# A change to a kernel

A Trainium2 kernel in Tile for eight cores. Each change is traced through the code before it is run; then its result is given, and at the end why.

## The inputs

From the reference program:

~~~python
D_MODEL = 1024
BATCH = 1
SEQ = 512
DEPTH = 1
RWKV_WIDTH = 512
HEAD_DIM = 64
N_HEADS = RWKV_WIDTH // HEAD_DIM
CONV_WIDTH = D_MODEL - RWKV_WIDTH
CONV_KERNEL = 31
CONV_PAD = CONV_KERNEL // 2
DECAY_LORA = 64
ICLR_LORA = 64
GATE_LORA = 160
N_DIR = 2
D_FF = 2816
LN_EPS = 1e-5
GN_EPS = 64e-5
NORM_EPS = 1e-12
DEEPNORM_ALPHA = (2.0 * DEPTH) ** 0.25
DEEPNORM_BETA = (8.0 * DEPTH) ** -0.25
SHIFT_COLS = 3 * RWKV_WIDTH + N_DIR * DECAY_LORA + N_DIR * ICLR_LORA + GATE_LORA
IN_COLS = SHIFT_COLS + 2 * CONV_WIDTH
RWKV_SPLITS = (RWKV_WIDTH, 2 * RWKV_WIDTH, 3 * RWKV_WIDTH,
               3 * RWKV_WIDTH + N_DIR * DECAY_LORA,
               3 * RWKV_WIDTH + N_DIR * DECAY_LORA + N_DIR * ICLR_LORA)
kernel_name = "hybrid_rwkv7_conformer_conv_deepnorm_encoder"
~~~

The reference program's inputs, by name, type and shape, before any split over the cores:

~~~text
x: bfloat16 [1, 512, 1024]
ffn1_w_in: bfloat16 [1, 1024, 5632]
ffn1_w_out: bfloat16 [1, 2816, 1024]
w_in: bfloat16 [1, 1024, 2976]
mu_prev: bfloat16 [1, 1952]
mu_next: bfloat16 [1, 1952]
w0: bfloat16 [1, 2, 512]
w2: bfloat16 [1, 2, 64, 512]
a0: bfloat16 [1, 2, 512]
a2: bfloat16 [1, 2, 64, 512]
g2: bfloat16 [1, 160, 512]
k_k: bfloat16 [1, 512]
k_a: bfloat16 [1, 512]
r_k: bfloat16 [1, 8, 64]
lnx_g: bfloat16 [1, 512]
lnx_b: bfloat16 [1, 512]
conv_dw: bfloat16 [1, 31, 512]
conv_b: bfloat16 [1, 512]
conv_ln_g: bfloat16 [1, 512]
conv_ln_b: bfloat16 [1, 512]
w_out: bfloat16 [1, 1024, 1024]
ffn2_w_in: bfloat16 [1, 1024, 5632]
ffn2_w_out: bfloat16 [1, 2816, 1024]
ln1_g: bfloat16 [1, 1024]
ln1_b: bfloat16 [1, 1024]
ln2_g: bfloat16 [1, 1024]
ln2_b: bfloat16 [1, 1024]
ln3_g: bfloat16 [1, 1024]
ln3_b: bfloat16 [1, 1024]
~~~

## The kernel

This version passes the check below. Parts that the changes do not touch are left out, as marked.

~~~python
import math
import concourse.bass as bass
from concourse import mybir, masks
F32 = mybir.dt.float32
BF = mybir.dt.bfloat16
I32 = mybir.dt.int32
ACT = mybir.ActivationFunctionType
OP = mybir.AluOpType
GROUP = [list(range(8))]
CORES = ("core_a", "core_b", "hbm")
ALPHA = 2.0 ** 0.25
S = math.exp(-0.5)
HID = (128, 128, 96)
def input_shard_spec():
    return {
# ... lines 16 to 19 left out
        "w2": (None, None, None, CORES),
# ... lines 21 to 23 left out
        "k_a": (None, CORES),
        "r_k": (None, CORES, None),
        "lnx_g": (None, CORES),
        "lnx_b": (None, CORES),
# ... lines 28 to 47 stand in the diff
        if self.wps is None:
            self.wps = self.psum.tile([128, 512], F32, name="warm", tag="warm", bufs=1)
# ... lines 50 to 60 stand in the diff
        self.ident = self.sb([128, 128], BF, "ident")
        masks.make_identity(nc, self.ident[:])
        self.it = self.sb([128, 2, 64], I32, "iota")
        g.iota(self.it[:, 0, :], pattern=[[1, 64]], base=0, channel_multiplier=0)
# ... lines 65 to 69 left out
        self.E = self.sb([128, 2, 64], BF, "E")
        v.tensor_tensor(
            self.E[:], self.ident[:, 0:64].unsqueeze(1).broadcast_to([128, 2, 64]),
            self.ident[:, 64:128].unsqueeze(1).broadcast_to([128, 2, 64]), OP.add)
        self.cen = self.sb([128, 64], BF, "cen")
        v.tensor_scalar(self.cen[:], self.E[:, 0, :], -1.0 / 64.0, None, OP.add)
        self.nE = self.sb([128, 64], BF, "nE")
        v.tensor_scalar(self.nE[:], self.E[:, 0, :], -1.0, None, OP.mult)
        self.bd1, self.bd64, self.bd512 = (self.sb([128, 128], BF, n) for n in ("bd1", "bd64", "bd512"))
# ... lines 79 to 82 left out
        self.onerow = self.sb([1, 128], BF, "onerow")
        v.memset(self.onerow[:], 1.0)
    def wkv_consts(self):
        v = self.nc.vector
        t, p = self.it[:, 0, :], self.it[:, 1, :]
        x = self.sb([128, 2, 64], I32, "xor")
        v.tensor_scalar(p, p, 63, None, OP.bitwise_and)
        v.tensor_tensor(x[:, 0, :], t, p, OP.bitwise_xor)
        v.tensor_tensor(x[:, 1, :], t, p, OP.subtract)
        tri = {}
        for nm, op in (("up_s", OP.is_gt), ("up_i", OP.is_ge), ("lo_s", OP.is_lt), ("lo_i", OP.is_le)):
            tri[nm] = self.sb([128, 64], BF, nm)
            v.tensor_scalar(tri[nm][:], x[:, 1, :], 0, None, op)
        self.tri = ((tri["up_i"], tri["up_s"], tri["lo_s"]), (tri["lo_i"], tri["lo_s"], tri["up_s"]))
        self.mpos, self.mneg = self.sb([128, 2, 64], BF, "mpos"), self.sb([128, 2, 64], BF, "mneg")
        self.mrev = self.sb([128, 64], BF, "mrev")
        for sl, a, i, b in ((slice(0, 64), "up_s", "up_i", "lo_s"), (slice(64, 128), "lo_s", "lo_i", "up_s")):
            v.tensor_copy(self.mpos[sl, 0, :], tri[a][sl])
            v.tensor_copy(self.mpos[sl, 1, :], tri[i][sl])
            v.tensor_scalar(self.mrev[sl], tri[b][sl], -1.0, None, OP.mult)
        v.tensor_scalar(self.mneg[:], self.mpos[:], -1.0, None, OP.mult)
        self.lvl = []
        for l in range(6):
            off = self.sb([128, 64], BF, "off%d" % l)
            xs = self.sb([128, 64], I32, "xsh", tag="xsh", bufs=2)
            v.tensor_scalar(xs[:], x[:, 0, :], l, None, OP.arith_shift_right)
            v.tensor_scalar(off[:], xs[:], 1, None, OP.is_equal)
            self.lvl.append(off)
        self.m2 = self.sb([128, 64], BF, "m2")
        v.tensor_tensor(self.m2[:], self.lvl[0][:], self.mrev[:], OP.mult)
    def load_ffn(self, which, split):
        nc, pid = self.nc, self.pid
        wi = self.ins["ffn%d_w_in" % which]
        wo = self.ins["ffn%d_w_out" % which]
        w = self.sb([128, 8, 2, 352], BF, "wup", tag="wup")
        d = self.sb([128, 3, 1024], BF, "wdn", tag="wdn")
        kk = 8 // split
        for q in range(split):
            yield
            for g in range(2):
                nc.sync.dma_start(
                    out=w[:, q * kk:(q + 1) * kk, g, :],
                    in_=wi[0, q * kk * 128:(q + 1) * kk * 128, bass.ds(pid * 352 + 2816 * g, 352)].rearrange("(k p) f -> p k f", p=128))
        yield
        nc.sync.dma_start(out=d[:, 0:2, :], in_=wo[0, 0:256, :].rearrange("(k p) f -> p k f", p=128))
        nc.sync.dma_start(out=d[0:96, 2, :], in_=wo[0, 256:352, :])
        yield w, d
    def load_params(self):
        nc, ins, pid = self.nc, self.ins, self.pid
        P = self.sb([128, 128], BF, "P")
# ... lines 133 to 147 left out
        for nm, src in (("mpl", "mu_prev"), ("mnl", "mu_next")):
# ... lines 149 to 162 left out
        self.w0row = self.sb([1, 128], BF, "w0row")
        nc.gpsimd.dma_start(out=self.w0row[:], in_=ins["w0"][0].rearrange("d c -> (d c)").unsqueeze(0))
        self.P = P
    def load_params_dyn(self):
        r = self.row["mp_r"]
        for i, nm in enumerate(("mu_prev", "mu_next")):
            src = self.ins[nm][0, bass.ds(self.pid * 64, 1088)].rearrange("(j c) -> j c", c=64)[0:17:8]
            self.nc.sync.dma_start(out=self.P[r + 3 * i:r + 3 * i + 3, :].rearrange("p (a b) -> p a b", a=2),
                                   in_=src.unsqueeze(1).broadcast_to([3, 2, 64]))
    def params_transpose(self):
        self.lab = "prm"
        nc = self.nc
        pt = self.ps([128, 1024], BF)
        nc.tensor.transpose(pt[:, 0:128], self.P[:], self.ident[:])
        self.prm = self.sb([128, 128], F32, "prm")
        nc.vector.tensor_copy(self.prm[:], pt[:, 0:128])
    def col(self, name, i=0, sl=slice(0, 128)):
        r = self.row[name] + i
# ... lines 181 to 187 stand in the diff
        v.tensor_tensor(c[:], pair[:, :, 0], pair[:, :, 1], OP.add)
        v.tensor_scalar(c[:], c[:], -1.0, 1.0, OP.mult, OP.add)
        v.tensor_copy(c[64:128, :], pair[64:128, :, 0])
        self.sh1 = self.sb([128, 3, 128], BF, "sh1")
        self.sh2 = self.sb([64, 3, 128], BF, "sh2")
        ef = self.E[:].rearrange("p a b -> p (a b)")
# ... lines 194 to 196 left out
        cl = self.sb([128, 4], F32, "cl")
        a, b = self.row["mpl"], self.row["mnl"]
        v.tensor_tensor(cl[:], self.prm[:, a:a + 4], self.prm[:, b:b + 4], OP.add)
        v.tensor_scalar(cl[:], cl[:], -1.0, 1.0, OP.mult, OP.add)
        lcol = lambda w, j: (cl[:, j:j + 1], self.prm[:, a + j:a + j + 1], self.prm[:, b + j:b + j + 1])[w]
        self.dl = {}
        for j in (0, 2):
            t = self.sb([128, 3, 128], BF, "dl")
# ... lines 205 to 210 left out
        self.dl[3] = t
        self.a2s = self.sb([128, 3, 128], BF, "a2s")
        for w in range(3):
            v.tensor_scalar(self.a2s[:, w, :], self.a2bd[:], lcol(w, 1), None, OP.mult)
# ... lines 215 to 217 left out
        self.dwd = self.sb([128, 16, 64], BF, "dwd")
        self.hdw = hdw = self.sb([128, 16], F32, "hdw")
        r = self.row["dw"]
        v.tensor_scalar(hdw[:], self.prm[:, r:r + 16], 0.5, None, OP.mult)
        self.nkk = self.sb([128, 1], F32, "nkkc")
        v.tensor_scalar(self.nkk[:], self.col("k_k"), -1.0, None, OP.mult)
        self.hka = self.sb([128, 2], F32, "hka")
        v.tensor_scalar(self.hka[:, 0:1], self.col("k_a"), 0.5, None, OP.mult)
        v.tensor_scalar(self.hka[:, 1:2], self.col("k_a"), -0.5, 1.0, OP.mult, OP.add)
        self.ha0 = self.sb([128, 1], F32, "ha0")
        v.tensor_scalar(self.ha0[:], self.col("a0"), 0.5, None, OP.mult)
# ... lines 229 to 236 stand in the diff
        self.wl = self.sb([128, 8, 416], BF, "wl")
        nc.sync.dma_start(out=self.wl[:], in_=wi[0, :, 1536:1952].rearrange("(k p) f -> p k f", p=128))
        self.wm = self.sb([128, 8, 5, 2, 64], BF, "wm")
        for j, base in enumerate((0, 512, 1024, 1952, 2464)):
# ... lines 241 to 244 left out
        self.w2bd = self.sb([128, 128], BF, "w2bd")
        self.a2bd = self.sb([128, 128], BF, "a2bd")
        nc.vector.memset(self.w2bd[:], 0.0)
        nc.vector.memset(self.a2bd[:], 0.0)
        for d in range(2):
            sl = slice(64 * d, 64 * d + 64)
# ... lines 251 to 256 left out
    def after(self, dma, anchor):
        self.tc.add_manual_dep(dma.ins, anchor.ins.name,
                               mybir.DependencyInfo(mybir.DependencyClass.Sync, mybir.DependencyReason.DATA), reason="pace")
    def load_wout(self, anchor):
        self.wo = self.sb([128, 16, 1024], BF, "wo")
        src = self.ins["w_out"][0].rearrange("(r c) f -> c r f", c=64)
        for t in (1, 0):
            for h in range(2):
                for q in range(2):
                    r0 = t * 8 + q * 4
                    d = self.nc.sync.dma_start(out=self.wo[64 * h:64 * h + 64, r0:r0 + 4, :], in_=src[:, r0:r0 + 4, :])
                    self.after(d, anchor)
    def up_tile_bank(self):
        self.lab = "up"
        return self.ps([128, 2, 256], F32, tag="up", bufs=3)
# ... lines 272 to 281 left out
        self.lab = "dn"
# ... lines 283 to 291 left out
    def bcast(self, pairs):
        tc = self.tc
        with tc.collective(replica_groups=GROUP, shared_outs=[d for d, _, _ in pairs], sems=len(pairs)) as cc:
            incs = [cc.remote_dma_broadcast_einops(d, s, remote_sem=sem, **kw) for (d, s, kw), sem in zip(pairs, cc.sems)]
            for (d, _, _), sem, inc in zip(pairs, cc.sems, incs):
# ... lines 297 to 300 left out
        self.lab = "sum"
# ... lines 302 to 311 left out
    def stats(self, zz, n):
        self.lab = "st"
        st = self.ps([128, 2, n])
# ... lines 315 to 326 left out
    def newton(self, var, n, parts=128, floor=1e-12):
        v = self.nc.vector
        if parts == 128:
            v.tensor_scalar(var[:], var[:], floor, None, OP.max)
        y = self.sb([parts, n], F32, "rs")
        t = self.sb([parts, n], F32, "rt")
        v.tensor_scalar(y[:].bitcast(I32), var[:].bitcast(I32), -0.5, 0x5F3759DF, OP.mult, OP.add)
        for _ in range(2):
            v.tensor_tensor(t[:], y[:], y[:], OP.mult)
            v.scalar_tensor_tensor(t[:], var[:], -0.5, t[:], OP.mult, OP.mult)
            v.scalar_tensor_tensor(y[:], t[:], 1.5, y[:], OP.add, OP.mult)
        return y
    def gain_tiles(self, ln, half=False):
        g = self.nc.gpsimd
        out = []
        for nm in ("_g", "_b"):
            t = self.sb([128, 8, 32], BF, ln + nm)
            r = self.row[ln + nm]
            src = self.prm[:, r:r + 8].unsqueeze(2).broadcast_to([128, 8, 32])
            if half:
                g.tensor_scalar(t[:], src, 0.5, None, OP.mult)
            else:
                g.tensor_copy(t[:], src)
            out.append(t)
        return out
    def norm(self, zz, st, n, gains, out):
        v = self.nc.vector
        rs = self.rstd(st, n, 1e-5)
        zc = self.sb([128, 8, n], BF, "zc", tag="zc%d" % n, bufs=1 + (n == 32))
        v.tensor_tensor(zc[:], zz[:, :, 0, :], st[:, 0, :].unsqueeze(1).broadcast_to([128, 8, n]), OP.subtract)
        G, B = gains
# ... lines 358 to 362 left out
    def run(self):
        tc = self.tc
        E = mybir.EngineType
        with tc.manual_schedule(engines={E.PE, E.Activation, E.DVE, E.SP}):
            self.body()
    def body(self):
        nc, ins, tc = self.nc, self.ins, self.tc
# ... lines 370 to 379 left out
        ld = self.load_ffn(1, 4)
# ... lines 381 to 386 left out
        w1, d1 = next(ld)
# ... lines 388 to 410 left out
        h0, h1 = (self.sb([128, 3, 256], BF, "hT", tag="hT", bufs=2) for _ in range(2))
        for j in range(3):
            self.swiglu(banks[j], h0, j)
        def up1(j, xk, w, h):
            b = self.up_tile_bank()
            for k in range(8):
                self.up_mm(b, w, j, k, xk(k))
            self.swiglu(b, h, j)
        x1k = lambda k: xT[1][:, k, :]
        up1(0, x1k, w1, h1)
        send = [self.sb([128, 8, 8, 32], BF, "send", tag="send", bufs=2) for _ in range(2)]
        recv = [self.sb([128, 8, 256], BF, "recv", tag="recv", bufs=2) for _ in range(2)]
# ... lines 423 to 435 stand in the diff
        for m in range(8):
            nc.tensor.transpose(tp[:, 64 * m:64 * m + 64], xo_tok[:, 128 * m:128 * m + 128], self.ident[0:64, 0:64])
        nc.scalar.copy(x_own[:].rearrange("p m h f -> p (m h f)"), tp[:, 0:512])
        self.x1 = [self.sb([128, 8, 32], BF, "x1") for _ in range(2)]
        self.x1a = [self.sb([128, 8, 8, 32], BF, "x1a", tag="xa", bufs=2) for _ in range(2)]
        lraw = [self.sb([128, 4, 32], BF, "lraw") for _ in range(2)]
        lall = [self.sb([128, 8, 4, 32], BF, "lall", tag="lall", bufs=2) for _ in range(2)]
        rep = dict(repeat="R p f -> S p R f")
# ... lines 444 to 448 left out
        def ln1_tail(h, zz):
            st = self.stats(zz, 32)
            self.norm(zz, st, 32, self.gains[1], [self.x1[h][:]])
        def ln1_lora(h):
            lp = self.ps([128, 4, 32])
            for j, n in enumerate((128, 128, 128, 32)):
# ... lines 455 to 458 left out
            return [(fl3(self.x1a[h]), fl2(self.x1[h]), rep), (fl3(lall[h]), fl2(lraw[h]), rep)]
        nc.gpsimd.memset(lraw[0][:, 3, :], 0.0)
        nc.gpsimd.memset(lraw[1][:, 3, :], 0.0)
        self.mixer_buffers()
        self.chunk_tiles()
        zz = ln1_head(0)
        self.down(h1, d1, send[1], range(2), "aa")
# ... lines 466 to 536 stand in the diff
        self.warm(3)
        st = []
        for h in range(2):
            st.append(self.stats(zz[h], 32))
            self.warm(1)
        for h in range(2):
            self.norm(zz[h], st[h], 32, self.gains[2], [x2[h][:]])
        nc.scalar.preload_act_table(ACT.Silu)
        self.bcast([(fl3(x2a[h]), fl2(x2[h]), rep) for h in range(2)])
        self.warm(15)
        send = [self.sb([128, 8, 8, 32], BF, "send", tag="send", bufs=2) for _ in range(2)]
        recv = [self.sb([128, 8, 256], BF, "recv", tag="recv", bufs=2) for _ in range(2)]
        hh = [self.sb([128, 3, 256], BF, "hT", tag="hT", bufs=2) for _ in range(2)]
# ... lines 550 to 560 left out
        def ln3_norm(h, zz):
            st = self.stats(zz, 32)
# ... lines 563 to 573 left out
        def store(h):
            o = self.outs[0][0]
            for a in range(4):
                eng = (nc.sync, nc.scalar)[a % 2]
# ... lines 578 to 595 left out
    th = None
    def mixer_buffers(self):
        g = self.nc.gpsimd
        self.raw = [self.sb([128, 516], BF, "raw") for _ in range(3)]
# ... lines 600 to 605 left out
        self.lora = self.sb([128, 4, 516], BF, "lora")
        g.memset(self.lora[:, :, 0:1], 0.0)
        g.memset(self.lora[:, :, 513:516], 0.0)
    def project(self, h, js):
        self.lab = "pj"
        nc = self.nc
        if 4 in js:
            self.th = self.sb([128, 256], BF, "th")
        th = self.th
        for j in js:
            p = self.ps([128, 256])
            for k in range(8):
                self.anchor = self.mm(p[:], self.wm[:, k, j, :, :].rearrange("p a c -> p (a c)"), self.x1a[h][:, :, k, :],
# ... lines 619 to 633 stand in the diff
        p = self.ps([128, 512])
        self.mm(p[:], self.sh1[:, j, :], self.raw[j][:, 1:513], start=True, stop=False)
        self.mm(p[:], self.sh2[:, j, :], self.raw[j][0:64, 2:514], start=False, stop=True)
        return p
    def lshift(self, j, n, mats):
        p = self.ps([128, 512])
        for w, off in enumerate((1, 0, 2)):
            self.mm(p[0:n], mats[0:n, w, :], self.lora[0:n, j, off:off + 512], start=(w == 0), stop=(w == 2))
        return p
    def chunk_tiles(self):
        sb = self.sb
        self.GR = ((0, 192), (192, 512))
        self.SUB = ((0, 1, 2), (3, 4, 5), (6, 7))
        self.vt = [sb([128, len(ns), 64], BF, "vt") for ns in self.SUB]
        self.XS = [sb([128, 64], BF, "XS") for _ in range(8)]
        g = self.nc.gpsimd
        g.memset(self.XS[0][0:64], 0.0)
        g.memset(self.XS[7][64:128], 0.0)
        self.rkd = sb([128, 512], BF, "rkd")
        self.vb = [sb([128, b - a], BF, "vb") for a, b in self.GR]
# ... lines 654 to 759 stand in the diff
            p = self.ps([128, 512])
            for i, off in enumerate((1, 0, 2)):
                self.mm(p[0:n], self.dl[j][0:n, i, :], self.lora[0:n, j, off:off + 512], start=(i == 0), stop=(i == 2))
            s.activation(gd[0:n, half, :], p[0:n], ACT.Tanh, scale=0.5)
            v.tensor_scalar(gd[0:n, half, :], gd[0:n, half, :], 1.0, None, OP.add)
        yield
        gp = self.ps([128, 256])
        for h in range(2):
            self.mm(gp[D[h]], self.g2h[:, 0, :], gd[:, 0, 256 * h:256 * h + 256], start=True, stop=False)
            self.mm(gp[D[h]], self.g2h[0:32, 1, :], gd[0:32, 1, 256 * h:256 * h + 256], start=False, stop=True)
        s.copy(self.gate[:], gp[:])
        yield
# ... lines 772 to 778 stand in the diff
            self.mm(bp[D[h]], self.rkb[:], self.rkd[:, 256 * h:256 * h + 256])
        v.tensor_tensor(self.bon[:], bp[:], self.vfull[:], OP.mult)
        v.tensor_scalar(self.bon[:], self.bon[:], self.col("lnx_b"), None, OP.add)
        v.tensor_tensor(self.bon[:], self.bon[:], self.gate[:], OP.mult)
        v.tensor_scalar(self.gate[:], self.gate[:], self.col("lnx_g"), None, OP.mult)
# ... lines 784 to 792 stand in the diff
                    self.mm(cp[D[h]], self.dwd[:, j, :], self.u[:, 256 * h + 2 * j:256 * h + 2 * j + 256], start=(j == 0), stop=(j == 15))
            yield
# ... lines 795 to 804 stand in the diff
        N = len(ns)
        ar = gr["ar"]
        o = ns[0] - gr["c0"] // 64
        ch = lambda t, d, i: t[D[d], 64 * (o + i):64 * (o + i) + 64]
        E0 = self.E[:, 0, :]
        bN = lambda t: t.unsqueeze(1).broadcast_to([128, N, 64])
        bufs = dict(M=2, MT=2, T=2, lt=5)
        def t64(name):
            if name in bufs:
                return sb([128, N, 64], BF, name, tag="%s_%d" % (name, si), bufs=bufs[name])[:]
            return sb([128, N, 64], BF, name)[:]
        pairs = [(i, d) for i in range(N) for d in range(2)]
        ab, ak = sb([128, N, 2, 64], BF, "ab"), sb([128, N, 2, 64], BF, "ak")
        f2 = lambda ap: ap.rearrange("p a t -> p (a t)")
        for dst, src, msk in ((ab, gr["be"], self.mneg), (ak, gr["kap"], self.mpos)):
# ... lines 820 to 824 left out
            if dst is ab:
# ... lines 826 to 828 left out
                M, MT = t64("M"), t64("MT")
# ... lines 830 to 839 left out
        bt, kt, vt = t64("bt"), t64("kt"), self.vt[si]
# ... lines 841 to 857 left out
        for l in range(1, 6):
# ... lines 859 to 865 left out
            if l < 5:
# ... lines 867 to 871 left out
                M = M2
# ... lines 873 to 878 left out
            MT = MT2
            yield
        for _ in sd:
            pass
        MX = sb([128, N, 2, 64], BF, "MX")
# ... lines 884 to 889 left out
        for d, off in ((0, 63), (1, 0)):
# ... lines 891 to 896 left out
        GT, H, R = t64("GT"), t64("H"), t64("R")
        v.tensor_tensor(GT, p[:], dW, OP.add)
        p = self.ps([128, N, 64])
        for i, d in pairs:
            self.mm(p[D[d], i, :], bt[D[d], i, :], MX[D[d], i, 1, :], start=True, stop=False)
            self.mm(p[D[d], i, :], kt[D[d], i, :], vt[D[d], i, :], start=False, stop=True)
        s.copy(H, p[:])
        p = self.ps([128, N, 64])
        for i, d in pairs:
            self.mm(p[D[d], i, :], MX[D[d], i, 0, :], ab[D[d], i, 1, :])
        v.tensor_tensor(R, p[:], ar[:, o:o + N, 1, :], OP.add)
        for i, n in enumerate(ns):
            self.ab[n], self.ak[n], self.MX[n] = ab[:, i, 1, :], ak[:, i, 1, :], MX[:, i, 1, :]
            self.GT[n], self.H[n], self.R[n] = GT[:, i, :], H[:, i, :], R[:, i, :]
        yield
# ... lines 912 to 946 stand in the diff
        yf = Y[:].rearrange("p n t -> p (n t)")
        s.activation(y2[:], yf, ACT.Square)
        v.tensor_tensor(yg[:], yf, self.gate[:], OP.mult)
        self.warm(1)
        st = self.ps([128, 256])
        self.mm(st[:], self.bd64[:], y2[:])
        var = sb([128, 256], F32, "gv")
        s.activation(var[:], st[:], ACT.Ln, bias=self.gneps[:])
        s.activation(var[:], var[:], ACT.Exp, scale=-0.5)
        v.tensor_tensor(yg[:], yg[:], var[:], OP.mult)
# ... lines 957 to 975 stand in the diff
        mean, var = sb([128, 32], F32, "cmean"), sb([128, 32], F32, "cvar")
        v.tensor_copy(mean[:], st[:, 0, :])
        v.tensor_tensor(var[:], mean[:], mean[:], OP.mult)
        yield
        v.tensor_tensor(var[:], st[:, 1, :], var[:], OP.subtract)
        v.tensor_scalar(var[:], var[:], 0.0, 1e-5, OP.max, OP.add)
        yield
        y, t = sb([128, 32], F32, "crs"), sb([128, 32], F32, "crt")
        v.tensor_scalar(y[:].bitcast(I32), var[:].bitcast(I32), -0.5, 0x5F3759DF, OP.mult, OP.add)
        zc = sb([128, 8, 32], BF, "czc")
        b = lambda t: t[:].unsqueeze(1).broadcast_to([128, 8, 32])
        v.tensor_tensor(zc[:], crecv[:], b(mean), OP.subtract)
        yield
        for _ in range(2):
# ... lines 990 to 992 left out
            yield
            v.scalar_tensor_tensor(y[:], t[:], 1.5, y[:], OP.add, OP.mult)
            yield
        G, B = self.gains["c"]
        v.tensor_tensor(zc[:], zc[:], b(y), OP.mult)
        yield
        v.tensor_tensor(zc[:], zc[:], G[:], OP.mult)
        v.tensor_tensor(zc[:], zc[:], B[:], OP.add)
        yield
        th = sb([128, 8, 32], BF, "cth")
        s.activation(th[:], zc[:], ACT.Tanh)
        yield
        self.yc = sb([128, 8, 32], BF, "yc")
# ... lines 1006 to 1015 stand in the diff
                    first = t == 1 and m == 0 and r == 0
# ... lines 1017 to 1022 stand in the diff
~~~

## The check

Each version is built for the chip and then run in the instruction-level simulator with its race detector on. The run must end, and the outputs must be finite and agree with the reference within bounds. A version can fail by a data race, a semaphore race, a deadlock, NaN or inf, wrong values, a read of memory that it has not written, or a refusal by the build. The simulator fills memory that was never written with NaN and refuses most reads of bytes that still belong to an earlier tile. Tile gives a tile its slot at its first write; tiles of one tag take their slots in the order in which the code first writes them, while other ready work may be reordered; a deadlock over slots is found when the kernel is built.

## Change 1, to the kernel above

~~~diff
--- before.py
+++ after.py
@@ -28,20 +28,92 @@
         "conv_dw": (None, None, CORES),
         "conv_b": (None, CORES),
     }
+class Model:
+    def __init__(self):
+        self.clock = dict(pe=0.0, v=0.0, s=0.0, g=0.0)
+        self.ready, self.read, self.stage = {}, {}, 0.0
+    def op(self, eng, cost, outs, ins, hop=0.16):
+        t = self.clock[eng]
+        for n in ins:
+            t = max(t, self.ready.get(n, 0.0) + hop)
+        t += cost
+        self.clock[eng] = t
+        for n in outs:
+            self.ready[n] = max(t, self.ready.get(n, 0.0))
+        for n in ins:
+            self.read[n] = max(t, self.read.get(n, 0.0))
+        if eng in "vs":
+            self.stage = max(self.stage, t)
+class Eng:
+    def __init__(self, model, key, real):
+        self.model, self.key, self.real = model, key, real
+    def __getattr__(self, name):
+        f = getattr(self.real, name)
+        def call(*a, **k):
+            aps = [x for x in list(a) + list(k.values()) if hasattr(x, "tensor")]
+            n = 1
+            for d in aps[0].shape[1:]:
+                n *= d
+            wide = any(x.dtype == F32 for x in aps)
+            rate = {"v": 1.04 if wide else 0.52, "s": 0.83, "g": 2.2}[self.key]
+            self.model.op(self.key, 0.07 + n * rate / 1000.0, [aps[0].tensor.name], [x.tensor.name for x in aps[1:]])
+            return f(*a, **k)
+        return call
+class Thread:
+    def __init__(self, name, gen, tag):
+        self.name, self.gen, self.tag, self.ready, self.wait, self.done = name, gen, tag, 0.0, (), False
 class Kernel:
     def __init__(self, tc, ins, outs, pool, psum):
         self.tc, self.nc, self.ins, self.outs = tc, tc.nc, ins, outs
         self.pool, self.psum = pool, psum
         self.n = 0
+        self.model = m = Model()
+        self.v, self.s, self.g = (Eng(m, k, e) for k, e in (("v", self.nc.vector), ("s", self.nc.scalar), ("g", self.nc.gpsimd)))
+        self.ring = {}
+    def sched(self, threads):
+        m = self.model
+        by = {t.name: t for t in threads}
+        live = list(threads)
+        while live:
+            can = [t for t in live if all(by[w].done for w in t.wait)]
+            when = lambda t: max([t.ready] + [by[w].ready for w in t.wait])
+            now = m.clock["pe"]
+            t = next((t for t in can if when(t) <= now + 0.03), None)
+            if t is None:
+                t = min(can, key=when)
+                gap = when(t) - now
+                n = int(gap * 0.8 / 0.11)
+                if n:
+                    self.warm(n, 256)
+                m.clock["pe"] = max(m.clock["pe"], when(t))
+            m.stage = 0.0
+            self.ptag = t.tag
+            try:
+                r = next(t.gen)
+                t.wait = tuple(r or ())
+            except StopIteration:
+                t.done = True
+                live.remove(t)
+                t.wait = ()
+            t.ready = m.stage
+        self.ptag = "g"
+    ptag = "g"
     def sb(self, shape, dtype=BF, name=None, tag=None, bufs=1):
         self.n += 1
         name = (name or "t") + "_%d" % self.n
         if tag:
             return self.pool.tile(shape, dtype, name=name, tag=tag, bufs=bufs)
         return self.pool.tile(shape, dtype, name=name)
-    def ps(self, shape, dtype=F32, tag="g", bufs=4):
+    def ps(self, shape, dtype=F32, tag=None, bufs=None):
         self.n += 1
-        return self.psum.tile(shape, dtype, name="%s_%d" % (self.lab, self.n), tag=tag, bufs=bufs)
+        tag = tag or self.ptag
+        bufs = {"g": 4, "up": 3}[tag]
+        t = self.psum.tile(shape, dtype, name="%s_%d" % (self.lab, self.n), tag=tag, bufs=bufs)
+        ring = self.ring.setdefault(tag, [])
+        ring.append(t[:].tensor.name)
+        if len(ring) > bufs:
+            self.model.ready[ring[-1]] = self.model.read.get(ring[-1 - bufs], 0.0)
+        return t
     lab = "p"
     wps = None
     def warm(self, n, cols=512):
@@ -50,11 +122,18 @@
         for _ in range(n):
             self.mm(self.wps[:, 0:cols], self.ident[:], self.ident[:].unsqueeze(1).broadcast_to([128, cols // 128, 128]))
     def mm(self, out, lhsT, rhs, start=True, stop=True, check=True):
+        cols = 1
+        for d in rhs.shape[1:]:
+            cols *= d
+        o = out.tensor.name
+        m = self.model
+        m.clock["pe"] = max(m.clock["pe"], m.ready.get(o, 0.0) if start and stop is False else 0.0)
+        m.op("pe", max(cols, 64) * 0.00046, [o], [lhsT.tensor.name, rhs.tensor.name])
         return self.nc.tensor.matmul(out, lhsT, rhs, start=start, stop=stop, skip_group_check=not check)
     def evac(self, eng, out, in_):
         if eng == "v":
-            return self.nc.vector.tensor_copy(out, in_)
-        return self.nc.scalar.copy(out, in_)
+            return self.v.tensor_copy(out, in_)
+        return self.s.copy(out, in_)
     def consts(self):
         nc = self.nc
         v, g = nc.vector, nc.gpsimd
@@ -181,7 +260,7 @@
         return self.prm[sl, r:r + 1]
     def derived(self):
         nc = self.nc
-        v, g = nc.vector, nc.gpsimd
+        v = nc.gpsimd
         rkv = slice(self.row["mp_r"], self.row["mp_r"] + 6)
         c = self.sb([128, 3], F32, "cmix")
         pair = self.prm[:, rkv].rearrange("p (two j) -> p j two", two=2)
@@ -229,8 +308,8 @@
         self.rkb = self.sb([128, 64], BF, "rkb")
         v.tensor_scalar(self.rkb[:], self.bd1[:, 0:64], 0.0, self.col("r_k"), OP.mult, OP.add)
     def conv_taps(self):
-        for j in range(16):
-            self.nc.scalar.mul(self.dwd[:, j, :], self.E[:, 0, :], self.hdw[:, j:j + 1])
+        self.nc.gpsimd.tensor_tensor(self.dwd[:], self.E[:, 0, :].unsqueeze(1).broadcast_to([128, 16, 64]),
+                                     self.hdw[:].unsqueeze(2).broadcast_to([128, 16, 64]), OP.mult)
     def load_mixer(self):
         nc, ins, pid = self.nc, self.ins, self.pid
         wi = ins["w_in"]
@@ -423,13 +502,12 @@
         flat = lambda t: t[:].rearrange("p s m f -> p s (m f)")
         self.down(h0, d1, send[0], range(4))
         self.a2a(recv[0][:], flat(send[0]))
+        self.wkv_consts()
+        up1(1, x1k, w1, h1)
         self.params_transpose()
-        up1(1, x1k, w1, h1)
-        self.wkv_consts()
         up1(2, x1k, w1, h1)
         nc.scalar.preload_act_table_set("natural_log_exp_and_others")
-        self.gains = {i: self.gain_tiles("ln%d" % i) for i in (1, 2, 3)}
-        self.gains["c"] = self.gain_tiles("conv_ln", True)
+        self.gains = {1: self.gain_tiles("ln1")}
         self.gneps = self.sb([128, 1], F32, "gneps")
         nc.gpsimd.memset(self.gneps[:], 64e-5)
         tp = self.ps([128, 1024], BF)
@@ -466,71 +544,89 @@
         ln1_tail(0, zz)
         self.down(h1, d1, send[1], range(2, 4), "aa")
         self.warm(2)
+        self.derived()
         self.bcast([(recv[1][:], flat(send[1]), dict(rearrange="R p S f -> S p R f"))] + ln1_lora(0))
-        self.derived()
+        self.conv_taps()
+        for i in (2, 3):
+            self.gains[i] = self.gain_tiles("ln%d" % i)
+        self.gains["c"] = self.gain_tiles("conv_ln", True)
         self.warm(6)
         zz = ln1_head(1)
         self.project(0, (1,))
         ln1_tail(1, zz)
-        self.conv_taps()
+        nc.scalar.preload_act_table_set("exp_and_others")
         self.project(0, (0, 2))
+        self.lora_in(0, lall[0])
         self.bcast(ln1_lora(1))
-        nc.scalar.preload_act_table_set("exp_and_others")
-        self.lora_in(0, lall[0])
-        pa = self.prep(0)
-        next(pa)
-        self.project(0, (4,))
-        next(pa)
-        self.project(0, (3,))
-        next(pa)
-        next(pa)
-        pb = self.prep(1)
-        self.lora_in(1, lall[1])
-        self.project(1, (1,))
-        next(pa)
-        next(pb)
-        self.project(1, (0,))
-        next(pa, None)
-        next(pb)
-        self.project(1, (2,))
-        self.load_wout(self.anchor)
-        ga = self.grp
-        next(pb)
-        wa = self.wkv(0, ga, "v", "a")
-        next(pb)
-        next(wa)
-        next(pb)
-        next(wa)
-        next(pb, None)
-        ld = self.load_ffn(2, 2)
-        for r in ld:
-            pass
-        w2, d2 = r
-        def filler():
+        m = self.model
+        t0 = max(m.clock.values())
+        for k in m.clock:
+            m.clock[k] = t0
+        m.ready[self.x1a[1][:].tensor.name] = t0 + 2.2
+        m.ready[lall[1][:].tensor.name] = t0 + 3.0
+        self.Yt = None
+        def second():
+            for j in (1, 0, 2):
+                self.project(1, (j,))
+                if j == 0:
+                    self.lora_in(1, lall[1])
+                yield
+            self.load_wout(self.anchor)
+            ld = self.load_ffn(2, 2)
+            for r in ld:
+                pass
+            self.w2d = r
+        def conv():
+            self.project(0, (4,))
+            yield
+            self.project(0, (3,))
+            yield ("second",)
             self.project(1, (4,))
             yield
             self.project(1, (3,))
             yield
             yield from self.conv()
             yield from self.gates()
+            yield ("R0", "R1", "J0", "J1")
             yield from self.bonus()
-        fl = filler()
-        def first():
-            yield from wa
+            yield from self.conv_ln()
+            nc.scalar.preload_act_table_set("natural_log_exp_and_others")
+            yield
+            yield from self.out_proj(1, lambda: self.yc)
+        def fwd():
+            yield ("S0",)
+            for i in range(7):
+                self.step(0, i, i + 1)
+                yield {2: ("S1",), 5: ("S2",)}.get(i)
+        def bwd():
+            yield ("S2",)
+            for i in range(7, 0, -1):
+                self.step(1, i, i - 1)
+                yield {6: ("S1",), 3: ("S0",)}.get(i)
+        def ybase():
             for i in range(3):
-                self.step(0, i, i + 1)
-                yield
-        live = [first(), self.wkv(1, self.grp, "a", "a"), self.wkv(2, self.grp, "a", "a")]
-        while live:
-            for q in list(live):
-                if next(q, 0) == 0:
-                    live.remove(q)
-            if next(fl, 0) == 0:
-                self.warm(1)
-        for _ in fl:
+                yield ("S%d" % i,)
+                self.y_base(i)
+            yield
+        P = self.prep
+        late = Thread("second", second(), "g")
+        late.ready = t0 + 2.2
+        one = P(1)
+        for k in one:
+            one[k].wait = ("second",) if k[0] != "K" else ()
+        zero = P(0)
+        def wkv(i):
+            yield ("J%d" % min(i, 1),)
+            yield from self.wkv(i, self.grp[min(i, 1)], *("va", "aa", "aa")[i])
+        th = [late, Thread("bwd", bwd(), "g"), Thread("fwd", fwd(), "g")]
+        th += list(one.values()) + [Thread("S1", wkv(1), "g"), Thread("S2", wkv(2), "g")]
+        th += list(zero.values()) + [Thread("S0", wkv(0), "up")]
+        th += [Thread("Y", ybase(), "up"), Thread("conv", conv(), "up")]
+        self.sched(th)
+        w2, d2 = self.w2d
+        self.rwkv_out()
+        for _ in self.out_proj(0, lambda: self.yrecv):
             pass
-        self.rwkv_out(self.conv_ln())
-        self.out_proj(0, self.yrecv)
         x2 = [self.sb([128, 8, 32], BF, "x2") for _ in range(2)]
         x2a = [self.sb([128, 8, 8, 32], BF, "x2a", tag="xa", bufs=2) for _ in range(2)]
         zz = [self.residual(self.mix[h][:], self.x1[h][:], 32) for h in range(2)]
@@ -619,15 +715,15 @@
                                       start=(k == 0), stop=(k == 7))
             o = 256 * h
             if j == 4:
-                nc.scalar.activation(th[:], p[:], ACT.Tanh, scale=0.5)
+                self.s.activation(th[:], p[:], ACT.Tanh, scale=0.5)
             elif j == 3:
-                nc.vector.scalar_tensor_tensor(self.u[0:64, o + 15:o + 271], th[0:64], 1.0, p[0:64], OP.add, OP.mult)
-                nc.vector.scalar_tensor_tensor(self.u[64:128, o + 14:o + 270], th[64:128], 1.0, p[64:128], OP.add, OP.mult)
+                self.v.scalar_tensor_tensor(self.u[0:64, o + 15:o + 271], th[0:64], 1.0, p[0:64], OP.add, OP.mult)
+                self.v.scalar_tensor_tensor(self.u[64:128, o + 14:o + 270], th[64:128], 1.0, p[64:128], OP.add, OP.mult)
             else:
-                nc.vector.tensor_copy(self.raw[j][0:64, o + 1:o + 257], p[0:64])
-                nc.scalar.copy(self.raw[j][64:128, o + 2:o + 258], p[64:128])
+                self.v.tensor_copy(self.raw[j][0:64, o + 1:o + 257], p[0:64])
+                self.s.copy(self.raw[j][64:128, o + 2:o + 258], p[64:128])
     def lora_in(self, h, lall):
-        self.nc.vector.tensor_copy(
+        self.v.tensor_copy(
             self.lora[:, :, 1 + 256 * h:257 + 256 * h].rearrange("p j (r f) -> p j r f", f=32),
             lall[:].rearrange("p r j f -> p j r f"))
     def shift(self, j):
@@ -654,106 +750,132 @@
         self.vfull = sb([128, 256], BF, "vfull")
         self.gate = sb([128, 256], BF, "gate")
         self.bon = sb([128, 256], F32, "bon")
+        self.grp = [{}, {}]
         self.ab, self.ak, self.MX, self.GT, self.H, self.R = ([None] * 8 for _ in range(6))
     def prep(self, gi):
-        nc = self.nc
-        v, s, g = nc.vector, nc.scalar, nc.gpsimd
+        v, s, g = self.v, self.s, self.g
         D = (slice(0, 64), slice(64, 128))
         sb = self.sb
         c0, c1 = self.GR[gi]
         w = c1 - c0
         nch = w // 64
-        alias = dict(rb="wd", ath="sq", be="kraw", beh="kb", kap="a", kah="ka")
+        alias = dict(be="kraw", beh="kb", kap="a", kah="ka")
         T = lambda name: sb([128, w], BF, name, tag="p%d_%s" % (gi, alias.get(name, name)))[:]
         TT = lambda o, a_, b_: v.tensor_tensor(o, a_, b_, OP.mult)
-        def lsh(j, n, mats):
+        G = self.grp[gi]
+        G["c0"] = c0
+        n64 = lambda t: t.rearrange("p (n t) -> p n t", t=64)
+        def lsh(j, mats):
             p = self.ps([128, w])
             for i, off in enumerate((1, 0, 2)):
-                self.mm(p[0:n], mats[0:n, i, :], self.lora[0:n, j, off + c0:off + c1], start=(i == 0), stop=(i == 2))
+                self.mm(p[:], mats[:, i, :], self.lora[:, j, off + c0:off + c1], start=(i == 0), stop=(i == 2))
             return p
         def sh(j):
             p = self.ps([128, w])
             self.mm(p[:], self.sh1[:, j, :], self.raw[j][:, 1 + c0:1 + c1], start=True, stop=False)
             self.mm(p[:], self.sh2[:, j, :], self.raw[j][0:64, 2 + c0:2 + c1], start=False, stop=True)
             return p
-        p = lsh(0, 128, self.dl[0])
-        wd = T("wd")
-        s.activation(wd, p[:], ACT.Tanh)
-        yield
-        sig = sb([64, nch, 128], BF, "sig")
-        for i0 in range(0, nch, 4):
-            n = min(4, nch - i0)
-            lw = self.ps([64, n, 128])
-            for i in range(n):
-                self.mm(lw[:, i, :], wd[:, 64 * (i0 + i):64 * (i0 + i) + 64], self.w2bd[:], start=True, stop=False)
-                self.mm(lw[:, i, :], self.onerow[:, 0:64], self.w0row[:], start=False, stop=True)
-            s.activation(sig[:, i0:i0 + n, :], lw[:], ACT.Tanh, scale=0.5)
-        v.tensor_scalar(sig[:], sig[:], 0.5, 0.5, OP.mult, OP.add)
-        yield
-        kp = sh(1)
-        sq, kraw, kb = T("sq"), T("kraw"), T("kb")
-        s.activation(sq, kp[:], ACT.Square, scale=self.nkk[:])
-        v.tensor_scalar(kraw, kp[:], self.nkk[:], None, OP.mult)
-        v.tensor_copy(kb, kp[:])
-        yield
-        ex = [self.ps([128, w]) for _ in range(3)]
-        for i in range(nch):
+        def decay():
+            self.lab = "dec"
+            p = lsh(0, self.dl[0])
+            wd = T("wd")
+            s.activation(wd, p[:], ACT.Tanh)
+            yield
+            sig = sb([64, nch, 128], BF, "sig")
+            for i0 in range(0, nch, 4):
+                n = min(4, nch - i0)
+                lw = self.ps([64, n, 128])
+                for i in range(n):
+                    self.mm(lw[:, i, :], wd[:, 64 * (i0 + i):64 * (i0 + i) + 64], self.w2bd[:], start=True, stop=False)
+                    self.mm(lw[:, i, :], self.onerow[:, 0:64], self.w0row[:], start=False, stop=True)
+                s.activation(sig[:, i0:i0 + n, :], lw[:], ACT.Tanh, scale=0.5)
+            v.tensor_scalar(sig[:], sig[:], 0.5, 0.5, OP.mult, OP.add)
+            yield
+            ex = [self.ps([128, w]) for _ in range(3)]
             for t in range(3):
-                for d in range(2):
-                    self.mm(ex[t][D[d], 64 * i:64 * i + 64], sig[:, i, D[d]], self.tri[d][t][0:64, 0:64])
-        e_in, e_ex, e_rest, e_inv = (T(n) for n in ("e_in", "e_ex", "e_rest", "e_inv"))
-        s.activation(e_ex, ex[1][:], ACT.Exp, scale=-S)
-        s.activation(e_in, ex[0][:], ACT.Exp, scale=-S)
-        s.activation(e_inv, ex[0][:], ACT.Exp, scale=S)
-        s.activation(e_rest, ex[2][:], ACT.Exp, scale=-S)
-        n2 = self.ps([64, nch])
-        for i in range(nch):
-            self.mm(n2[:, i:i + 1], sq[0:64, 64 * i:64 * i + 64], self.bd1[0:64, 0:1])
-        n2s = sb([64, nch], F32, "n2s")
-        v.tensor_scalar(n2s[:], n2[:], 1e-24, None, OP.max)
-        y = self.newton(n2s, nch, 64, 1e-24)
-        yb = sb([64, nch], BF, "yb")
-        v.tensor_copy(yb[:], y[:])
-        yield
-        p = lsh(1, 128, self.a2s)
-        ath = T("ath")
-        s.activation(ath, p[:], ACT.Tanh, bias=self.ha0[:], scale=0.5)
-        rb_ps = self.ps([128, w])
-        for i in range(nch):
-            self.mm(rb_ps[:, 64 * i:64 * i + 64], yb[:, i:i + 1].broadcast_to([64, 128]), self.E[0:64, 0, :])
-        nkk, nka, a, ka, kd = (T(n) for n in ("nkk", "nka", "a", "ka", "kd"))
-        TT(nkk, kraw, rb_ps[:])
-        v.tensor_scalar(a, ath, 0.5, 0.5, OP.mult, OP.add)
-        v.tensor_scalar(ka, ath, self.hka[:, 0:1], self.hka[:, 1:2], OP.mult, OP.add)
-        TT(nka, nkk, a)
-        TT(kd, kb, ka)
-        yield
-        rp = sh(0)
-        rb = T("rb")
-        s.copy(rb, rp[:])
-        vp = sh(2)
-        vb = self.vb[gi]
-        s.copy(vb[:], vp[:])
-        n64 = lambda t: t.rearrange("p (n t) -> p n t", t=64)
-        ar = sb([128, nch, 2, 64], BF, "ar")
-        be, kap, beh, kah = (T(n) for n in ("be", "kap", "beh", "kah"))
-        TT(ar[:, :, 0, :], n64(nkk), n64(e_ex))
-        TT(be, nka, e_inv)
-        TT(ar[:, :, 1, :], n64(rb), n64(e_in))
-        TT(kap, kd, e_inv)
-        TT(beh, nka, e_rest)
-        TT(kah, kd, e_rest)
-        g.tensor_tensor(self.rkd[:, c0:c1], rb, kd, OP.mult)
-        self.grp = dict(ar=ar, be=be, kap=kap, beh=beh, kah=kah, e_in=e_in, vb=vb, c0=c0)
-        if gi == 0:
-            g.tensor_copy(self.vfull[0:64, 0:192], vb[0:64, :])
-        else:
-            g.tensor_copy(self.vfull[0:64, 192:256], vb[0:64, 0:64])
-            g.tensor_copy(self.vfull[64:128, :], vb[64:128, 64:320])
+                for i in range(nch):
+                    for d in range(2):
+                        self.mm(ex[t][D[d], 64 * i:64 * i + 64], sig[:, i, D[d]], self.tri[d][t][0:64, 0:64])
+            for n, t, c in (("e_inv", 0, S), ("e_ex", 1, -S), ("e_in", 0, -S), ("e_rest", 2, -S)):
+                G[n] = T(n)
+                s.activation(G[n], ex[t][:], ACT.Exp, scale=c)
+        def keys():
+            self.lab = "key"
+            kp = sh(1)
+            sq, kraw, kb = T("sq"), T("kraw"), T("kb")
+            s.activation(sq, kp[:], ACT.Square, scale=self.nkk[:])
+            v.tensor_scalar(kraw, kp[:], self.nkk[:], None, OP.mult)
+            v.tensor_copy(kb, kp[:])
+            G["kb"] = kb
+            yield
+            n2 = self.ps([64, nch])
+            for i in range(nch):
+                self.mm(n2[:, i:i + 1], sq[0:64, 64 * i:64 * i + 64], self.bd1[0:64, 0:1])
+            n2s = sb([64, nch], F32, "n2s")
+            v.tensor_scalar(n2s[:], n2[:], 1e-24, None, OP.max)
+            yield
+            y, t, yb = sb([64, nch], F32, "rs"), sb([64, nch], F32, "rt"), sb([64, nch], BF, "yb")
+            v.tensor_scalar(y[:].bitcast(I32), n2s[:].bitcast(I32), -0.5, 0x5F3759DF, OP.mult, OP.add)
+            yield
+            for i in range(2):
+                v.tensor_tensor(t[:], y[:], y[:], OP.mult)
+                yield
+                v.scalar_tensor_tensor(t[:], n2s[:], -0.5, t[:], OP.mult, OP.mult)
+                yield
+                v.scalar_tensor_tensor((y, yb)[i][:], t[:], 1.5, y[:], OP.add, OP.mult)
+                yield
+            rb_ps = self.ps([128, w])
+            for i in range(nch):
+                self.mm(rb_ps[:, 64 * i:64 * i + 64], yb[:, i:i + 1].broadcast_to([64, 128]), self.E[0:64, 0, :])
+            G["nkk"] = T("nkk")
+            TT(G["nkk"], kraw, rb_ps[:])
+        def iclr():
+            self.lab = "icl"
+            p = lsh(1, self.a2s)
+            ath = T("ath")
+            s.activation(ath, p[:], ACT.Tanh, bias=self.ha0[:], scale=0.5)
+            a, ka = T("a"), T("ka")
+            v.tensor_scalar(a, ath, 0.5, 0.5, OP.mult, OP.add)
+            v.tensor_scalar(ka, ath, self.hka[:, 0:1], self.hka[:, 1:2], OP.mult, OP.add)
+            G["a"], G["ka"] = a, ka
+            yield
+        def rv():
+            self.lab = "rv"
+            vp = sh(2)
+            vb = G["vb"] = self.vb[gi]
+            s.copy(vb[:], vp[:])
+            if gi == 0:
+                g.tensor_copy(self.vfull[0:64, 0:192], vb[0:64, :])
+            else:
+                g.tensor_copy(self.vfull[0:64, 192:256], vb[0:64, 0:64])
+                g.tensor_copy(self.vfull[64:128, :], vb[64:128, 64:320])
+            yield
+            rp = sh(0)
+            rb = G["rb"] = T("rb")
+            s.copy(rb, rp[:])
+        def join():
+            yield tuple(n + str(gi) for n in "DKAR")
+            nkk, a, ka, kb, rb = (G[n] for n in ("nkk", "a", "ka", "kb", "rb"))
+            nka, kd = T("nka"), T("kd")
+            ar = G["ar"] = sb([128, nch, 2, 64], BF, "ar")
+            TT(nka, nkk, a)
+            TT(ar[:, :, 0, :], n64(nkk), n64(G["e_ex"]))
+            TT(kd, kb, ka)
+            be = G["be"] = T("be")
+            TT(be, nka, G["e_inv"])
+            TT(ar[:, :, 1, :], n64(rb), n64(G["e_in"]))
+            kap = G["kap"] = T("kap")
+            TT(kap, kd, G["e_inv"])
+            beh, kah = G["beh"], G["kah"] = T("beh"), T("kah")
+            g.tensor_tensor(beh, nka, G["e_rest"], OP.mult)
+            g.tensor_tensor(kah, kd, G["e_rest"], OP.mult)
+            g.tensor_tensor(self.rkd[:, c0:c1], rb, kd, OP.mult)
+        return {k: Thread(k + str(gi), f(), "g") for k, f in
+                (("D", decay), ("K", keys), ("A", iclr), ("R", rv), ("J", join))}
     def gates(self):
         self.lab = "gate"
         nc = self.nc
-        v, s = nc.vector, nc.scalar
+        v, s = self.v, self.s
         D = (slice(0, 64), slice(64, 128))
         gd = self.sb([128, 8, 256], BF, "gd", tag="xT", bufs=2)[:].rearrange("p a b -> p (a b)")[:, 0:1024].rearrange("p (a b) -> p a b", a=2)
         for half, (j, n) in enumerate(((2, 128), (3, 32))):
@@ -772,7 +894,7 @@
     def bonus(self):
         self.lab = "bon"
         nc = self.nc
-        v = nc.vector
+        v = self.v
         D = (slice(0, 64), slice(64, 128))
         bp = self.ps([128, 256])
         for h in range(2):
@@ -784,9 +906,9 @@
         yield
     def conv(self):
         self.lab = "cv"
-        s = self.nc.scalar
+        s = self.s
         D = (slice(0, 64), slice(64, 128))
-        cp = self.ps([128, 256], tag="up", bufs=3)
+        cp = self.ps([128, 256])
         for j0 in range(0, 16, 4):
             for j in range(j0, j0 + 4):
                 for h in range(2):
@@ -795,10 +917,11 @@
         csend, self.crecv = self.sb([128, 256], BF, "csend"), self.sb([128, 8, 32], BF, "crecv")
         s.activation(csend[:], cp[:], ACT.Identity, bias=self.col("conv_b"))
         self.a2a(self.crecv[:], csend[:].rearrange("p (s f) -> p s f", f=32))
+        self.model.ready[self.crecv[:].tensor.name] = self.model.clock["s"] + 3.0
         yield
     def wkv(self, si, gr, e0, e1):
         nc = self.nc
-        v, s, g = nc.vector, nc.scalar, nc.gpsimd
+        v, s, g = self.v, self.s, self.g
         D = (slice(0, 64), slice(64, 128))
         sb = self.sb
         ns = self.SUB[si]
@@ -912,35 +1035,26 @@
     def step(self, d, n, to):
         self.lab = "stp"
         sl = (slice(0, 64), slice(64, 128))[d]
-        p = self.ps([128, 64], tag=("up", "g")[d], bufs=(3, 4)[d])
+        p = self.ps([128, 64])
         self.mm(p[sl], self.E[sl, 0, :], self.H[n][sl], start=True, stop=False)
         self.mm(p[sl], self.GT[n][sl], self.XS[n][sl], start=False, stop=True)
         self.evac("va"[d], self.XS[to][sl], p[sl])
-    def rwkv_out(self, cl):
+    def y_base(self, si):
+        self.lab = "Y"
+        if si == 0:
+            self.Y = self.ps([128, 4, 64])
+        D = (slice(0, 64), slice(64, 128))
+        for i, n in enumerate(self.SUB[si]):
+            o = self.Y[D[n // 4], n % 4, :]
+            self.mm(o, self.MX[n], self.ab[n], start=(n % 4 == 0), stop=False, check=False)
+            self.mm(o, self.vt[si][:, i, :], self.ak[n], start=False, stop=False, check=False)
+    def rwkv_out(self):
         self.lab = "Y"
         nc = self.nc
-        v, s, g = nc.vector, nc.scalar, nc.gpsimd
+        v, s = nc.vector, nc.scalar
         D = (slice(0, 64), slice(64, 128))
         sb = self.sb
-        Y = self.ps([128, 4, 64], tag="up", bufs=3)
-        for i in range(7):
-            if i >= 3:
-                self.step(0, i, i + 1)
-            self.step(1, 7 - i, 6 - i)
-            if i == 0:
-                for n in range(8):
-                    o = Y[D[n // 4], n % 4, :]
-                    vt = [self.vt[k][:, n - ns[0], :] for k, ns in enumerate(self.SUB) if n in ns][0]
-                    self.mm(o, self.MX[n], self.ab[n], start=(n % 4 == 0), stop=False, check=False)
-                    self.mm(o, vt, self.ak[n], start=False, stop=False, check=False)
-            else:
-                self.warm(1, 256)
-            next(cl, None)
-            next(cl, None)
-            next(cl, None)
-        for _ in cl:
-            pass
-        nc.scalar.preload_act_table_set("natural_log_exp_and_others")
+        Y = self.Y
         for n in (3, 4, 2, 5, 1, 6, 0, 7):
             self.mm(Y[D[n // 4], n % 4, :], self.XS[n][:], self.R[n], start=False, stop=(n in (0, 7)), check=False)
         y2, yg = sb([128, 256], BF, "y2"), sb([128, 256], F32, "yg")
@@ -957,19 +1071,18 @@
         ysend, self.yrecv = sb([128, 256], BF, "ysend"), sb([128, 8, 32], BF, "yrecv")
         v.tensor_tensor(ysend[:], yg[:], self.bon[:], OP.add)
         self.a2a(self.yrecv[:], ysend[:].rearrange("p (s f) -> p s f", f=32))
-        self.out_proj(1, self.yc)
-        self.warm(2)
+        self.warm(10, 256)
     def conv_ln(self):
         self.lab = "cln"
         nc = self.nc
-        v, s = nc.vector, nc.scalar
+        v, s = self.v, self.s
         sb = self.sb
         crecv = self.crecv
         cz = sb([128, 8, 2, 32], BF, "cz")
         v.tensor_copy(cz[:, :, 0, :], crecv[:])
         v.tensor_tensor(cz[:, :, 1, :], crecv[:], crecv[:], OP.mult)
         yield
-        st = self.ps([128, 2, 32], tag="up", bufs=3)
+        st = self.ps([128, 2, 32])
         for r in range(8):
             self.mm(st[:], self.bd512[:], cz[:, r], start=(r == 0), stop=(r == 7))
         yield
@@ -1006,10 +1119,11 @@
         v.scalar_tensor_tensor(self.yc[:], th[:], 1.0, zc[:], OP.add, OP.mult)
         yield
     def out_proj(self, t, src):
-        self.lab = "op"
         D = (slice(0, 64), slice(64, 128))
+        src = src()
         if t == 1:
-            self.mix = [self.ps([128, 8, 32], tag="up", bufs=3) for _ in range(2)]
+            self.lab = "mix"
+            self.mix = [self.ps([128, 8, 32], tag="up") for _ in range(2)]
         for m in range(8):
             for r in range(8):
                 for h in range(2):
@@ -1017,6 +1131,7 @@
                     last = t == 0 and m == 7 and r == 7
                     self.mm(self.mix[h][:, m, :], self.wo[D[h], 8 * t + r, 128 * m:128 * m + 128], src[D[h], r, :],
                             start=first, stop=last, check=False)
+            yield
 def kernel(tc, ins, outs):
     with tc.sbuf_pool(name="sbuf", bufs=1) as pool, tc.psum_pool(name="psum", bufs=1) as psum:
         Kernel(tc, ins, outs, pool, psum).run()
~~~

### Trace

1. Hunks in order.
- `Model`, `Eng`, `Thread` and `sched` are build-time Python: they estimate clocks and choose the order in which generators emit code.
- `ps` takes its tag from `self.ptag`: "g" has 4 banks and "up" has 3, beside the one "warm" bank.
- `mm` and `evac` feed the model.
- `derived` moves to GpSimd through `v`. `conv_taps` becomes one GpSimd `tensor_tensor` on `dwd`, `E` and `hdw`.
- `wkv_consts`, `params_transpose`, the gains, `derived` and the table preloads are reordered.
- The interleaving by hand becomes threads: second, bwd, fwd, D/K/A/R/J for groups 1 and 0, S0 to S2, Y and conv.
- `prep` is split into five generators. The aliases `rb="wd"` and `ath="sq"` are dropped, and `beh` and `kah` move to GpSimd.
- `y_base` is split out of `rwkv_out`. `out_proj` becomes a generator.

2. Operands on GpSimd. In the printed lines `derived` reads `self.prm`, `self.E` and other SBUF tiles, and `params_transpose` copies PSUM into `prm` first. The Trainium skill's PSUM page bars GpSimd from PSUM, and no printed operand there is PSUM. `beh`, `kah` and `rkd` in `join` read `nka`, `kd`, `e_rest` and `rb`, all from `T`, hence SBUF. The name `g` no longer exists in `derived`. Its left-out lines are not visible; every printed use is `v`.

3. `conv_taps`. The output is [128,16,64]; `E[:, 0, :]` gains a middle dimension and `hdw[:]` a last one, both broadcast to [128,16,64]. `hdw` is written in `derived`, which is now called earlier. The shapes agree.

4. Aliases in `join`. Could `be` overwrite `kraw` while it is needed? `kraw` is last read by `TT(G["nkk"], kraw, rb_ps[:])` in `keys`, and J waits for K. `kap` takes the slot of `a`, whose reader `TT(nka, nkk, a)` is earlier. `beh` takes `kb` and `kah` takes `ka`, both read by `TT(kd, kb, ka)` before. Each first write comes after the last read of the earlier tile.

5. PSUM slots. `decay` holds three "g" tiles in `ex` but evacuates all three by the `Exp` loop without a yield between. `keys` and `iclr` release each tile within one segment. In "up", `Y` takes one bank and `mix` takes two, which is exactly three. If `mix` is written before `S0` ends, one bank remains for `S0`, and whether that suffices depends on left-out wkv lines. This stays a possibility only.

6. The scheduler's first trips. Before `sched`, every clock is set to `t0`, and `late.ready = t0 + 2.2`. The other threads start with `ready = 0.0` and `wait = ()` from `Thread.__init__`, unless set. The list order is late, bwd, fwd, D1, K1, A1, R1, J1, S1, S2, D0 and so on.
- Trip 1: `now = t0`. For late, `when` is t0 + 2.2, above `now + 0.03`, so it is passed over. bwd has `when` 0 and runs; it yields `("S2",)` and emits nothing.
- Trip 2: late is again passed over. bwd is not in `can`, since S2 is not done. fwd runs and yields `("S0",)`.
- Trip 3: late is passed over; bwd and fwd are blocked. D1 is blocked by "second".

7. What about K1 on trip 3? The deciding line is `one[k].wait = ("second",) if k[0] != "K" else ()`. For k = "K" the wait is empty, and no line sets that thread's `ready`. So `can` includes K1 and `when` is 0, which is at most `t0 + 0.03`. `next(...)` picks K1 on trip 3, before late has emitted anything. No estimate of cost enters this choice, because bwd and fwd emitted no instruction.

8. What does K1 read? `keys` starts with `kp = sh(1)`. For gi = 1, `GR[1] = (192, 512)`, so c0 = 192, c1 = 512, w = 320. The matmuls read `self.raw[1][:, 193:513]` and `self.raw[1][0:64, 194:514]`.

9. Who has written those columns? `project(0, (1,))`, before the scheduler, has o = 0 and writes `raw[1][0:64, 1:257]` and `raw[1][64:128, 2:258]`. The rest comes from `project(1, (1,))` with o = 256: columns 257 to 512 in the lower half and 258 to 513 in the upper. That call is the first body of `second()`, which has not run. Hence columns 257 to 512 of partitions 0 to 63, and 258 to 512 of the upper half, have no projection write ahead of this read.

10. Could ordering by Tile repair this? Dependencies follow the traced code: the read is traced first, so the later `tensor_copy` into `raw[1]` becomes a write after a read and waits for the matmul. PE and DVE are also under `manual_schedule`. Nothing moves the write forward. In the passing code `self.project(1, (1,))` stood before the second `next(pb)`, the one that reached `kp = sh(1)`, so that order has been lost.

11. Could a memset cover the columns? The lines after the `raw` allocation in `mixer_buffers` are left out. The printed sibling `lora` clears only columns 0 and 513 to 515. A full clear of `raw` is not shown; if it existed, the keys of group 1 would be finite but computed from zeros, which is still wrong. `raw` has no tag of its own and each allocation gets a distinct name, so on the printed lines the columns are memory never written.

12. The rest, briefly. K0 reads `raw[1][:, 1:193]` and `[0:64, 2:194]`, all written by `project(0, (1,))`. D1, A1 and R1 wait for "second". J1 later yields its own four names. Its first wait, "second", is also fulfilled in the end, because late comes due once the clock advances or nothing else is ready. conv waits for "second" before `project(1, ...)`, and `self.w2d` is set when `second` ends. `y_base` starts at n = 0 and n = 4 on different partition halves, thus different quadrants. The zero region on the Trainium skill's PSUM page is per bank and quadrant, so those two starts do not clear each other.

13. Weighing. The certain fault is K1's first segment: it is emitted on the third scheduler trip, with an empty wait, and reads the second half of `raw[1]` before any printed write. It is met early and on every schedule. Wrong finite values would follow if unseen lines clear the whole tile. The possible "up" bank pressure and the missing name `g` rest on lines not printed. The forecast is a failure by reading memory that was never written.

Verdict before the run: it reads memory that it has not written, or goes out of bounds (chance of passing: 6 in 100).

### Result

The version read memory that it had not written, or went out of bounds.

~~~text
concourse.bass_interp.WorkerFailure: Worker process crashed during simulation: 1 (exit code 1), 2 (exit code 1), 3 (exit code 1), 4 (exit code 1), 5 (exit code 1), 6 (exit code 1), 7 (exit code 1), 8 (exit code 1)
Worker 1 raised RuntimeError: Attempt to read data for sbuf tensor raw_93_524 (id: 78) accessed memory that's partially uninitialized
(The other workers' errors are in this exception's `raised`, and on stderr.)
~~~

## Trying a fix

Steps 7 to 9 found this fault: `raw_93_524` is one of the `raw` tiles, and K1's `kp = sh(1)` is emitted before `project(1, (1,))`, leaving columns from 257 unwritten. The exemption of "K" must go, so that K1 too waits for "second".

~~~diff
--- before.py
+++ after.py
@@ -614,5 +614,5 @@
         one = P(1)
         for k in one:
-            one[k].wait = ("second",) if k[0] != "K" else ()
+            one[k].wait = ("second",)
         zero = P(0)
         def wkv(i):
~~~

All three calls of `project(1, ...)` and `lora_in(1, ...)` are now emitted before any thread of group 1 reads, and "second" itself waits for nothing, so no cycle arises. Group 0 reads only columns up to 193. The order of the other threads shifts a little, which could exhaust the four "g" or three "up" banks where left-out lines of `wkv` hold tiles across a yield. The failing version did build, so that risk looks small; a fault hidden behind the first read remains possible. Chance of passing: 85 in 100.

The patched version passed the check.

The pass confirms that waiting for "second" ends the early read; the patched version was not run on a chip. It cures the fault but adds more order than needed: K1 now also waits for projections 0 and 2 and for `lora_in(1, ...)`, none of which it reads. Giving `project(1, (1,))` a thread of its own, for which K1 waits, would avoid that. "columns from 257 unwritten" holds for the lower half; the upper starts at 258. "All three calls of `project(1, ...)`" overlooks the two in `conv`.

## Why change 1 failed

The rule, taken from the code and the message: a segment of a thread may be emitted only once the writer of every column that the segment reads has been traced. In the kernel before the change, straight-line code kept it: `self.project(1, (1,))` stood ahead of every `next(pb)`. A chip would be harmed too: the matmul would take stale SBUF bytes as keys, and the later projection is traced after that read (not run).

The trace in hindsight. Steps 6 to 9 decided it, by the true cause. Step 9 is false only in "The rest comes from `project(1, (1,))`": lower-half column 513, which `[0:64, 194:514]` also reads, lies outside both projections' writes. Step 10 is false in "before the second `next(pb)`, the one that reached `kp = sh(1)`": the first trip ends after `wd`, the second after `sig`, so the third reaches `kp`; the projection still came first. Step 12 is false in "all written by `project(0, (1,))`": upper-half column 1 lies outside its `2:258`, and its writer is left out. Step 11 left a full clear of `raw` open; the message refutes one. Steps 2 and 5 left open the name `g` and the "up" banks, which rest on left-out lines; the program was built and reached simulation, so neither stopped the build, and the patched version, which keeps both, passed.

To carry over. When straight-line emission becomes threads chosen by readiness, check the waits ahead of each segment of a thread against every column that the segment reads, and trace the scheduler's first trips for a thread whose wait is empty.
